# A change to a kernel

A Trainium2 kernel in Tile for eight cores. Each change is traced through the code before it is run; then its result is given, and at the end why.

## The inputs

From the reference program:

~~~python
D_MODEL = 1024
BATCH = 1
SEQ = 512
DEPTH = 2
GRID_W = 64
CTX_LEN = 256
RET_HEADS = 4
RET_DIM = 64
RET_W = RET_HEADS * RET_DIM
RET_CHUNK = 128
MLA_HEADS = 8
MLA_NOPE = 64
MLA_ROPE = 32
MLA_V = 64
MLA_Q_RANK = 256
MLA_KV_RANK = 128
MLA_W = MLA_HEADS * MLA_V
POOL_GROUPS = 4
POOL_WINDOWS = (2, 4, 8, 16)
POOL_W = D_MODEL - RET_W - MLA_W
POOL_GDIM = POOL_W // POOL_GROUPS
MIX_W = RET_W + MLA_W + POOL_W
IN_SIZES = (RET_W, RET_W, RET_W, RET_W, MLA_Q_RANK, MLA_KV_RANK, MLA_ROPE, POOL_W)
IN_W = sum(IN_SIZES)
D_FF = 4 * D_MODEL
Q_BLOCK = 128
ROPE_BASE = 10000.0
EPS = 1e-6
kernel_name = "hybrid_retention_mla_pool_dit"
_drawn_inputs = setup_float32
def setup_float32(seed: int = 0) -> dict:
    key = jax.random.key(0)
    ks = jax.random.split(key, 20)
    f32 = jnp.float32
    def nrm(k, shape, fan_in):
        return jax.random.normal(k, shape, f32) * (fan_in ** -0.5)
    def gain(k, shape):
        return 1.0 + 0.02 * jax.random.normal(k, shape, f32)
    base = 1.0 - 2.0 ** (-5.0 - jnp.arange(RET_HEADS, dtype=f32))
    logit = jnp.log(base) - jnp.log1p(-base)
    ret_decay_logit = jnp.broadcast_to(logit, (DEPTH, 2, RET_HEADS)) + 0.1 * jax.random.normal(ks[12], (DEPTH, 2, RET_HEADS), f32)
    return {
        "x": jax.random.normal(ks[0], (BATCH, SEQ, D_MODEL), f32),
        "c": jax.random.normal(ks[1], (BATCH, D_MODEL), f32),
        "ctx": jax.random.normal(ks[2], (BATCH, CTX_LEN, D_MODEL), f32),
        "c_ctx": jax.random.normal(ks[3], (D_MODEL,), f32),
        "w_ada": nrm(ks[4], (DEPTH, D_MODEL, 6 * D_MODEL), D_MODEL),
        "b_ada": 0.01 * jax.random.normal(ks[5], (DEPTH, 6 * D_MODEL), f32),
        "norm_mix": gain(ks[6], (DEPTH, D_MODEL)),
        "w_in": nrm(ks[7], (DEPTH, D_MODEL, IN_W), D_MODEL),
        "q_norm": gain(ks[8], (DEPTH, MLA_Q_RANK)),
        "w_uq": nrm(ks[9], (DEPTH, MLA_Q_RANK, MLA_HEADS * (MLA_NOPE + MLA_ROPE)), MLA_Q_RANK),
        "kv_norm": gain(ks[10], (DEPTH, MLA_KV_RANK)),
        "w_ukv": nrm(ks[11], (DEPTH, MLA_KV_RANK, MLA_HEADS * (MLA_NOPE + MLA_V)), MLA_KV_RANK),
        "ret_decay_logit": ret_decay_logit,
        "w_pool": nrm(ks[13], (DEPTH, POOL_GROUPS, POOL_GDIM, POOL_GDIM), POOL_GDIM),
        "pool_scale": 1.0 + 0.1 * jax.random.normal(ks[14], (DEPTH, POOL_W), f32),
        "w_out": nrm(ks[15], (DEPTH, MIX_W, D_MODEL), MIX_W),
        "norm_mlp": gain(ks[16], (DEPTH, D_MODEL)),
        "w_ff1": nrm(ks[17], (DEPTH, D_MODEL, D_FF), D_MODEL),
        "w_ff2": nrm(ks[18], (DEPTH, D_FF, D_MODEL), D_FF),
        "norm_final": gain(ks[19], (D_MODEL,)),
    }
def setup_float32(seed=0):
    import zlib
    import numpy as np
    out = dict(_drawn_inputs(seed))
    spreads = {}
    factors = {'norm_mix': 4.255, 'q_norm': 8.0, 'kv_norm': 8.0, 'norm_mlp': 2.839, 'norm_final': 2.899}
    for name, (base, spread) in spreads.items():
        noise = np.random.default_rng([zlib.crc32(name.encode()), seed]).standard_normal(out[name].shape)
        drawn = base * np.exp(spread * noise) if base else spread * noise
        out[name] = __import__('jax').numpy.asarray(drawn.astype(out[name].dtype))
    for name, factor in factors.items():
        out[name] = (out[name] * factor).astype(out[name].dtype)
    return out
def setup_inputs():
    return {k: jnp.asarray(v).astype(jnp.bfloat16) for k, v in setup_float32(0).items()}
~~~

## The kernel

This version passes the check below. Parts that the changes do not touch are left out, as marked.

~~~python
from contextlib import ExitStack
import numpy as np
import concourse.bass as bass
from concourse import mybir
from concourse.masks import make_identity
BF = mybir.dt.bfloat16
F32 = mybir.dt.float32
H16 = mybir.dt.float16
A = mybir.AluOpType
AF = mybir.ActivationFunctionType
X = mybir.AxisListType.X
EPS = 1e-6
def input_shard_spec():
    ax = ("core_a", "core_b", "hbm")
    return {
        "x": (None, ax, None),
        "ctx": (None, ax, None),
        "c": (None, ax),
        "c_ctx": (ax,),
        "w_ada": (None, ax, None),
        "w_ff1": (None, None, ax),
        "w_ff2": (None, ax, None),
    }
def _f16(a):
    return np.ascontiguousarray(a).astype(np.float16)
def _angles(dim):
    n = dim // 4
    inv = 10000.0 ** (-np.arange(n, dtype=np.float64) / n)
    t = np.arange(512)
    row, col = t // 64, t % 64
    return np.concatenate([row[:, None] * inv, col[:, None] * inv], axis=-1)
# ... lines 32 to 64 left out
def kernel(tc, ins, outs):
    nc = tc.nc
    t_fin, t_qk, t_q, t_kpe, t_perm, t_band = _tables()
    d_qk = nc.inline_tensor(t_qk, name="tab_qk")
    d_q = nc.inline_tensor(t_q, name="tab_q")
    d_kpe = nc.inline_tensor(t_kpe, name="tab_kpe")
    d_perm = nc.inline_tensor(t_perm, name="tab_perm")
    d_sel = nc.inline_tensor(_f16(t_fin[:, 0:240]), name="tab_sel")
    d_avg = nc.inline_tensor(np.ascontiguousarray(t_fin[:, 240:]), name="tab_avg")
    d_band = nc.inline_tensor(t_band, name="tab_band")
    base = np.zeros((8, 128, 2), np.float32)
    base[4:, :, 0] = 256.0
    base[4:, :, 1] = 128.0
    d_base = nc.inline_tensor(base, name="tab_base")
    es = ExitStack()
    sb = es.enter_context(tc.sbuf_pool(name="sb", bufs=1))
    psa = es.enter_context(tc.psum_pool(name="psa", bufs=2))
    psb = es.enter_context(tc.psum_pool(name="psb", bufs=4))
    V, S, T, G, SP = nc.vector, nc.scalar, nc.tensor, nc.gpsimd, nc.sync
    sync_dep = mybir.DependencyInfo(mybir.DependencyClass.Sync, mybir.DependencyReason.DATA)
    pid = nc.partition_id()
    hf = pid // 4
    hd = pid % 4
    def after(i, *deps):
        for d in deps:
            tc.add_manual_dep(i.ins, d.ins.name, sync_dep, reason="pace")
        return i
    WARM = {0: 1, 2: 1, 3: 5, 9: 2, 10: 2, 15: 1, 17: 1, 42: 2, 47: 1, 51: 9, 56: 7, 92: 2, 125: 7, 129: 6}
    nps = [0]
    def fill(t):
        for _ in range(WARM.get(nps[0], 0)):
            T.matmul(t[:, 0:512], lhsT=wz[:, 0:128], rhs=wz[:], start=True, stop=True)
        nps[0] += 1
        return t
    def pA():
        return fill(psa.tile([128, 1024], F32, name=f"pA{nps[0]}_", tag="A"))
    def pB():
        return fill(psb.tile([128, 512], F32, name=f"pB{nps[0]}_", tag="B"))
    def st(shape, dt, name, l=""):
        return sb.tile(shape, dt, name=f"{name}{l}", tag=name)
    es.enter_context(tc.manual_schedule())
    rows1 = sb.tile([128, 128], BF, name="rows1")
    rows2 = sb.tile([14, 128], BF, name="rows2")
    crow = sb.tile([2, 128], BF, name="crow")
    ada = sb.tile([128, 6144], BF, name="ada")
    xt = sb.tile([96, 1024], BF, name="xt")
    wAg = sb.tile([128, 8, 256], BF, name="wAg")
    wAc = sb.tile([128, 8, 416], BF, name="wAc")
    wB = sb.tile([128, 8, 256], BF, name="wB")
    wuq = sb.tile([128, 2, 128], BF, name="wuq")
    wukv = sb.tile([128, 128], BF, name="wukv")
    wout = sb.tile([128, 8, 1024], BF, name="wout")
    w1 = sb.tile([128, 8, 512], BF, name="w1")
    w2 = sb.tile([128, 4, 1024], BF, name="w2")
    tabqk = sb.tile([128, 1024], H16, name="tabqk")
    tabq = sb.tile([128, 512], H16, name="tabq")
    tabk = sb.tile([128, 64], H16, name="tabk")
    perm = sb.tile([128, 128], H16, name="perm")
    band = sb.tile([128, 1280], H16, name="band")
    hbase = sb.tile([128, 2], F32, name="hbase")
    dec = sb.tile([1, 16], BF, name="dec")
    pscale = sb.tile([128, 2], BF, name="pscale")
    wpool = sb.tile([64, 2, 64], BF, name="wpool")
    def win(l):
        return ins["w_in"][l].rearrange("(k p) n -> p k n", p=128)
    def load_wac(l, k0, k1):
        return SP.dma_start(out=wAc[:, k0:k1], in_=win(l)[:, k0:k1, 1024:1440])
    def load_wag(l):
        return SP.dma_start(out=wAg[:], in_=win(l)[:, :, 768:1024])
    def load_wb(l, c, src):
        return SP.dma_start(out=wB[:, :, c:c + 64], in_=win(l)[:, :, bass.ds(hd * 64 + src, 64)])
    def load_small(l):
        src = ins["w_uq"][l].rearrange("(k p) n -> p k n", p=128)
        a = SP.dma_start(out=wuq[:, :, 0:96], in_=src[:, :, bass.ds(pid * 96, 96)])
        b = SP.dma_start(out=wukv[:], in_=ins["w_ukv"][l, :, bass.ds(pid * 128, 128)])
        return a, b
    def load_wout(l, i):
        src = ins["w_out"][l]
        if i < 2:
            return SP.dma_start(out=wout[0:64, 4 * i:4 * i + 4, :], in_=src[256 + 256 * i:512 + 256 * i, :].rearrange("(r p) n -> p r n", p=64))
        off = hf * 768 if i == 2 else 768 - hf * 768
        return SP.dma_start(out=wout[64:128, 4 * i - 8:4 * i - 4, :], in_=src[bass.ds(off, 256), :].rearrange("(r p) n -> p r n", p=64))
    def load_w1(l, k0, k1):
        return SP.dma_start(out=w1[:, k0:k1, :], in_=ins["w_ff1"][l].rearrange("(k p) n -> p k n", p=128)[:, k0:k1, :])
    def load_w2(l, k0, k1):
        return SP.dma_start(out=w2[:, k0:k1, :], in_=ins["w_ff2"][l].rearrange("(k p) n -> p k n", p=128)[:, k0:k1, :])
    def load_ada(l, j0, j1):
        return SP.dma_start(out=ada[:, j0 * 1024:j1 * 1024], in_=ins["w_ada"][l, :, j0 * 1024:j1 * 1024])
    SP.dma_start(out=crow[0:1, :], in_=ins["c"][:, :])
    SP.dma_start(out=crow[1:2, :], in_=ins["c_ctx"][:].unsqueeze(0))
    load_ada(0, 0, 2)
    S.dma_start(out=xt[0:64, :], in_=ins["x"][0])
    S.dma_start(out=xt[64:96, :], in_=ins["ctx"][0])
    S.preload_act_table_set("natural_log_exp_and_others")
    SP.dma_start(out=hbase[:], in_=d_base[bass.ds(pid, 1)].rearrange("o p n -> (o p) n"))
    S.dma_start(out=dec[:], in_=ins["ret_decay_logit"][:, :, :].rearrange("l d h -> (l d h)").unsqueeze(0))
    SP.dma_start(out=rows1[0:96, :], in_=ins["b_ada"][:, :].rearrange("l (r p) -> (l r) p", p=128))
    SP.dma_start(out=rows1[96:112, :], in_=ins["norm_mix"][:, :].rearrange("l (r p) -> (l r) p", p=128))
    SP.dma_start(out=tabqk[:], in_=d_qk[:, :])
    load_wac(0, 0, 4)
    SP.dma_start(out=rows1[112:128, :], in_=ins["norm_mlp"][:, :].rearrange("l (r p) -> (l r) p", p=128))
    SP.dma_start(out=rows2[0:8, :], in_=ins["norm_final"][:].rearrange("(r p) -> r p", p=128))
    SP.dma_start(out=rows2[8:12, :], in_=ins["q_norm"][:, :].rearrange("l (r p) -> (l r) p", p=128))
    SP.dma_start(out=rows2[12:14, :], in_=ins["kv_norm"][:, :])
    ident = sb.tile([128, 128], BF, name="ident")
    make_identity(nc, ident[:])
    eps = sb.tile([128, 1], F32, name="eps")
    V.memset(eps[:], EPS)
    wz = sb.tile([128, 512], BF, name="wz")
    V.memset(wz[:], 0.0)
    ones = {}
    for n in (1024, 256, 128, 64):
        ones[n] = sb.tile([128, 128], BF, name=f"ones{n}")
        V.memset(ones[n][:], 1.0 / n)
    one_row = sb.tile([1, 128], BF, name="one_row")
    V.memset(one_row[:], 1.0)
    mxz = sb.tile([128, 6, 97], H16, name="mxz")
    vv = sb.tile([128, 6, 128], H16, name="vv")
    hL = sb.tile([128, 8, 512], H16, name="hL")
    hC = sb.tile([128, 8, 256], H16, name="hC")
    cL = sb.tile([128, 3, 512], H16, name="cL")
    cC = sb.tile([128, 3, 256], H16, name="cC")
    kf = sb.tile([128, 768], H16, name="kf")
    mixr = [sb.tile([128, 8, t], H16, name=f"mixr{t}") for t in (96, 64)]
    LATP = ((0, 3), (3, 6), (6, 8))
    CTXP = ((0, 4), (4, 8))
    ffrL = [sb.tile([128, 8, (b - a) * 64], H16, name=f"ffrL{a}") for a, b in LATP]
    ffrC = [sb.tile([128, 8, (b - a) * 32], H16, name=f"ffrC{a}") for a, b in CTXP]
    modg = [sb.tile([128, 8, n], F32, name=f"modg{i}") for i, n in enumerate((32, 64, 96))]
    ofin = [wout[:, j, :].rearrange("p (b c) -> p b c", b=8) for j in range(4)]
    shared = [hL[:], hC[:], cL[:], cC[:], kf[64:96], wout[:]] + [t[:] for t in mixr + ffrL + ffrC + modg]
    io = sb.tile([128, 1280], H16, name="io")
    G.iota(io[:, 0:1024].rearrange("p (a b) -> p a b", a=4), [[-128, 4], [1, 256]], base=0, channel_multiplier=-1, allow_small_or_imprecise_dtypes=True)
    G.iota(io[:, 1024:1280].rearrange("p (a b) -> p a b", a=2), [[-128, 2], [1, 128]], base=0, channel_multiplier=-1, allow_small_or_imprecise_dtypes=True)
    iof = sb.tile([128, 512], H16, name="iof")
    G.iota(iof[:].rearrange("p (a b) -> p a b", a=2), [[-128, 2], [1, 256]], base=256, channel_multiplier=-1, allow_small_or_imprecise_dtypes=True)
    iob = sb.tile([128, 512], H16, name="iob")
# ... lines 202 to 204 left out
    G.memset(vv[:, :, 64:128], 1.0)
    cc = es.enter_context(tc.collective(replica_groups=[list(range(8))], shared_outs=shared, sems=48))
    sems = list(cc.sems)
    def send(dst, src, repeat=None, rearrange=None, sync=None, sizes=None):
        s = sems.pop(0)
        inc = cc.remote_dma_broadcast_einops(dst, src, remote_sem=s, repeat=repeat, rearrange=rearrange, sizes=sizes)
        trig = cc.last_trigger
        cc.wait_inc(s, inc, acquire=[dst if sync is None else sync])
        return trig
    def send_tok(dst, src):
        n = dst.shape[2]
        return send(dst.rearrange("p k (r t) -> p k r t", r=8), src, repeat="R p k t -> S p k R t", sync=dst)
    pt = psb.tile([128, 144], BF, name="ptr", tag="B")
    T.transpose(pt[:, 142:144], crow[:], ident[0:2, 0:2])
    cT = sb.tile([128, 144], F32, name="cT")
    V.tensor_copy(cT[:, 142:144], pt[:, 142:144])
    nfin = cT[:, 128:136]
    sc = sb.tile([128, 2], F32, name="sc")
    S.activation(sc[:], cT[:, 142:144], AF.Exp, scale=-1.0)
    V.tensor_scalar(sc[:], sc[:], 1.0, None, A.add)
    V.reciprocal(sc[:], sc[:])
    scb = sb.tile([128, 2], H16, name="scb")
    V.tensor_tensor(scb[:], sc[:], cT[:, 142:144], A.mult)
    modf = [sb.tile([128, 6, 8, 2], F32, name=f"modf{l}") for l in range(2)]
    ms_inst = []
    def mods_send(j0, j1, dst):
        p = pB()
        n = (j1 - j0) * 16
        for m in range(j0 * 8, j1 * 8):
            o = (m - j0 * 8) * 2
            T.matmul(p[:, o:o + 2], lhsT=ada[:, m * 128:(m + 1) * 128], rhs=scb[:], start=True, stop=True)
        ms = st([128, n], F32, f"ms{n}")
        ms_inst.append(V.tensor_copy(ms[:], p[:, 0:n]))
        return send(dst[:], ms[:], repeat="R p f -> S p R f")
    def mods_recv(l, j0, j1, dst):
        n = (j1 - j0) * 16
        mv = modf[l][:, j0:j1].rearrange("p j k g -> p (j k g)")
        V.tensor_reduce(mv, dst[:].rearrange("p r c -> p c r"), axis=X, op=A.add)
        m3 = modf[l][:, j0:j1].rearrange("p j k g -> p (j k) g")
        bb = cT[:, 48 * l + j0 * 8:48 * l + j1 * 8].unsqueeze(2).to_broadcast([128, n // 2, 2])
        V.tensor_tensor(m3, m3, bb, A.add)
    def make_gain(l, j, c0, name):
        g = sb.tile([128, 8, 2], F32, name=name)
        nb = cT[:, c0:c0 + 8].unsqueeze(2).to_broadcast([128, 8, 2])
        V.scalar_tensor_tensor(g[:], modf[l][:, j], 1.0, nb, A.add, A.mult)
        return g
    TT = (64, 32)
    C0 = (0, 64)
    x = [sb.tile([128, 8, n], F32, name=f"x{n}") for n in TT]
    xg = [sb.tile([128, 8, n], F32, name=f"xg{n}") for n in TT]
    sq = [sb.tile([128, 8, n], BF, name=f"sq{n}") for n in TT]
    h = [sb.tile([128, 8, n], H16, name=f"h{n}") for n in TT]
    def build_lg():
        pd = pB()
        T.matmul(pd[:, 0:16], lhsT=one_row[:], rhs=dec[:], start=True, stop=True)
        V.tensor_copy(dsel[:].unsqueeze(2), pd[:, 0:16].rearrange("p (a h) -> p a h", h=4)[:, :, bass.ds(hd, 1)])
        S.activation(dab[:], dsel[:], AF.Abs)
        S.activation(dab[:], dab[:], AF.Exp, scale=-1.0)
        S.activation(dab[:], dab[:], AF.Ln, bias=1.0)
    def build_lg2():
        V.scalar_tensor_tensor(lg[:], dsel[:], 0.0, dab[:], A.min, A.subtract)
        V.tensor_scalar(nlg[:], lg[:], -1.0, None, A.mult)
        V.tensor_scalar(lgb[:], lg[:], hbase[:, 0:1], None, A.mult)
        lgb1 = lgb[:].rearrange("p (l d) -> p l d", d=2)[:, :, 1]
        V.tensor_scalar(lgb1, lgb1, -1.0, None, A.mult)
    dsel = sb.tile([128, 4], F32, name="dsel")
    dab = sb.tile([128, 4], F32, name="dab")
    lg = sb.tile([128, 4], F32, name="lg")
    nlg = sb.tile([128, 4], F32, name="nlg")
    lgb = sb.tile([128, 4], F32, name="lgb")
    dpos = sb.tile([128, 1280], H16, name="dpos")
    def build_pos(op, dst):
        for lo, hi, c in ((0, 1024, 0), (1024, 1280, 1)):
            V.tensor_scalar(dst[:, lo:hi], io[:, lo:hi], hbase[:, c:c + 1], 0.0, A.add, op)
    D = [sb.tile([128, 1792], H16, name="D")] * 2
    E1 = sb.tile([128, 1280], H16, name="E1")
    E2 = sb.tile([128, 1280], H16, name="E2")
    E3 = sb.tile([128, 1024], H16, name="E3")
    def decay_exp_a(l):
        n = 1280 if l == 0 else 1024
        S.activation(E1[:, 0:n], dpos[:, 0:n], AF.Exp, scale=lg[:, 2 * l:2 * l + 1])
        S.activation(E2[:, 0:n], io[:, 0:n], AF.Exp, scale=nlg[:, 2 * l + 1:2 * l + 2])
    def decay_exp_b(l):
        S.activation(E3[:, 0:512], iof[:], AF.Exp, scale=lg[:, 2 * l:2 * l + 1], bias=lgb[:, 2 * l:2 * l + 1])
        S.activation(E3[:, 512:1024], iob[:], AF.Exp, scale=lg[:, 2 * l + 1:2 * l + 2], bias=lgb[:, 2 * l + 1:2 * l + 2])
    def decay_mul(l):
        e = G
        e.tensor_tensor(D[l][:, 0:1024], E1[:, 0:1024], E2[:, 0:1024], A.mult)
        if l == 0:
            e.tensor_tensor(D[l][:, 1536:1792], E1[:, 1024:1280], E2[:, 1024:1280], A.mult)
    def decay_add(l):
        G.tensor_tensor(D[l][:, 1024:1536], E3[:, 0:512], E3[:, 512:1024], A.add)
    px = psb.tile([128, 8, 96], BF, name="px", tag="B")
    for k in range(8):
        T.transpose(px[:, k, :], xt[:, k * 128:(k + 1) * 128], ident[0:96, 0:96])
    for g in range(2):
        S.copy(x[g][:], px[:, :, C0[g]:C0[g] + TT[g]])
    for g in range(2):
        S.activation(sq[g][:], x[g][:], AF.Square)
    build_pos(A.max, dpos)
    mods_send(0, 2, modg[0])
    build_pos(A.min, io)
    build_lg()
    after(load_wac(0, 4, 8), ms_inst[0])
    load_wb(0, 0, 0)
    load_wb(0, 64, 256)
    SP.dma_start(out=tabk[64:128, :], in_=d_kpe[bass.ds(pid, 1)].rearrange("o p n -> (o p) n"))
    pn = pB()
    for g in range(2):
        for k in range(8):
            T.matmul(pn[:, C0[g]:C0[g] + TT[g]], lhsT=ones[1024][:], rhs=sq[g][:, k, :], start=k == 0, stop=k == 7)
    r0 = st([128, 96], F32, "rn")
    S.activation(r0[:], pn[:, 0:96], AF.Ln, bias=eps[:])
    S.activation(r0[:], r0[:], AF.Exp, scale=-0.5)
    build_lg2()
    T.transpose(pt[:, 0:128], rows1[:], ident[:])
    T.transpose(pt[:, 128:142], rows2[:], ident[0:14, 0:14])
    S.copy(cT[:, 0:142], pt[:, 0:142])
    for g in range(2):
        c = slice(C0[g], C0[g] + TT[g])
        V.tensor_tensor(xg[g][:], x[g][:], r0[:, c].unsqueeze(1).to_broadcast([128, 8, TT[g]]), A.mult)
    def norm_sq(g, k0, k1, gain, eng=None):
        S.activation(sq[g][:, k0:k1], x[g][:, k0:k1], AF.Square)
        (eng or V).tensor_tensor(xg[g][:, k0:k1], x[g][:, k0:k1], gain[:, k0:k1, g:g + 1].to_broadcast([128, k1 - k0, TT[g]]), A.mult)
    def norm_sum(pn, g, k0, k1, off=None):
        o = C0[g] if off is None else off
        for k in range(k0, k1):
            T.matmul(pn[:, o:o + TT[g]], lhsT=ones[1024][:], rhs=sq[g][:, k, :], start=k == 0, stop=k == 7)
    def norm_rstd(pn, g, off=None):
        o = C0[g] if off is None else off
        r = st([128, TT[g]], F32, f"rn{g}")
        S.activation(r[:], pn[:, o:o + TT[g]], AF.Ln, bias=eps[:])
        S.activation(r[:], r[:], AF.Exp, scale=-0.5)
        return r
    def norm_apply(r, g, k0, k1, shift):
        shp = [128, k1 - k0, TT[g]]
        V.tensor_tensor(xg[g][:, k0:k1], xg[g][:, k0:k1], r[:].unsqueeze(1).to_broadcast(shp), A.mult)
        V.tensor_tensor(h[g][:, k0:k1], xg[g][:, k0:k1], shift[:, k0:k1, g:g + 1].to_broadcast(shp), A.add)
        dst = (hL, hC)[g]
        return send_tok(dst[:, k0:k1], h[g][:, k0:k1])
    silug = sb.tile([128, 4, 96], H16, name="silug")
    def prep_weights(l):
        wk2 = st([128, 8, 64], BF, "wk2", l)
        V.tensor_copy(wk2[:, :, 0:32], wAc[:, :, 384:416])
        V.tensor_copy(wk2[:, :, 32:48], wAc[:, :, 400:416])
        V.tensor_copy(wk2[:, :, 48:64], wAc[:, :, 384:400])
        return wk2
    def prep_uq():
        V.tensor_copy(wuq[:, :, 96:112], wuq[:, :, 80:96])
        V.tensor_copy(wuq[:, :, 112:128], wuq[:, :, 64:80])
    def prep_vm(l):
        wvm = st([128, 8], F32, "wvm", l)
        V.tensor_reduce(wvm[:], wB[:, :, 128:192], axis=X, op=A.add)
        V.tensor_scalar(wvm[:], wvm[:], 1.0 / 64.0, None, A.mult)
        return wvm
    def prep_v(l, wvm, eng, mid=None):
        wvu = st([128, 8, 128], H16, "wvu", l)
        G.tensor_copy(wvu[:, :, 64:128], wB[:, :, 192:256])
        if mid:
            mid()
        eng.tensor_tensor(wvu[:, :, 0:64], wB[:, :, 128:192], wvm[:].unsqueeze(2).to_broadcast([128, 8, 64]), A.subtract)
        return wvu
    kt_inst = []
    wd = psa.tile([128, 1024], F32, name="wd", tag="A")
    def dum(n):
        for _ in range(n):
            T.matmul(wd[:, 0:512], lhsT=wz[:, 0:128], rhs=wz[:], start=True, stop=True)
    def own_mm(l, g, wk2):
        n = TT[g]
        ms = (2,) if l == 1 and g == 1 else (2, 0, 1)
# ... lines 375 to 385 left out
        for k in range(8):
            T.matmul(pk[0:64, 0:n], lhsT=wk2[:, k, :], rhs=h[g][:, k, :], start=k == 0, stop=k == 7)
        return n, ms, m0, sqc, pcv, pk
    def own_stage(l, g, wk2):
        return own_red(l, g, own_mm(l, g, wk2))
    def own_red(l, g, parts):
        n, ms, m0, sqc, pcv, pk = parts
# ... lines 393 to 405 left out
        q0 = 0 if m0 == 0 else 1
        S.activation(rc[:, q0:2], p2[:, 0:128].rearrange("p (m t) -> p m t", t=64)[:, q0:2, 0:n], AF.Ln, bias=eps[:])
        S.activation(rc[:, q0:2], rc[:, q0:2], AF.Exp, scale=-0.5)
        cn = st([128, 3, n], H16, f"cn{n}", l)
        for m in ms:
# ... lines 411 to 416 left out
    def gate_stage(l):
        pg = pB()
        for i in range(2):
            for g in range(2 - l):
                for k in range(8):
                    T.matmul(pg[:, i * 128 + C0[g]:i * 128 + C0[g] + TT[g]], lhsT=wAg[:, k, i * 128:i * 128 + 128], rhs=h[g][:, k, :], start=k == 0, stop=k == 7)
        Tq = 96 if l == 0 else 64
        pgv = pg[:, 0:256].rearrange("p (i t) -> p i t", t=128)[:, :, 0:Tq]
        sg_ = st([128, 2, 96], F32, "sg", l)
        sg = sg_[:, :, 0:Tq]
        S.activation(sg, pgv, AF.Exp, scale=-1.0)
        S.activation(sg, sg, AF.Ln, bias=1.0)
        S.activation(sg, sg, AF.Exp, scale=-1.0)
        sv = silug[64:128, :, 0:Tq].rearrange("p (i e) t -> p e i t", e=2)
        for e in range(2):
            V.tensor_tensor(sv[:, e], pgv[e * 64:e * 64 + 64], sg[e * 64:e * 64 + 64], A.mult)
# ... lines 433 to 435 left out
    def qk_lat(M, parts=((0, 8),), mid=None):
        l = M.l
        qk = pB()
        for i, (k0, k1) in enumerate(parts):
            if i:
                mid()
            for k in range(k0, k1):
                T.matmul(qk[:], lhsT=wB[:, k, 0:128], rhs=hL[:, k, :], start=k == 0, stop=k == 7)
        M.qks = st([128, 512], H16, "qks", l)
        S.copy(M.qks[:], qk[:])
        M.qh = st([64, 384], H16, "qh", l)
        M.kh = st([64, 768], H16, "kh", l)
    def qk_rope(M):
        pp = pB()
        T.matmul(pp[:], lhsT=perm[:], rhs=M.qks[:], start=True, stop=True)
        rt1 = st([128, 512], H16, "rt1", M.l)
        rt2 = st([128, 512], H16, "rt2", M.l)
        V.tensor_tensor(rt1[:], M.qks[:], tabqk[:, 0:512], A.mult)
        V.tensor_tensor(rt2[:], pp[:], tabqk[:, 512:1024], A.mult)
        V.tensor_tensor(M.qh[:, 0:256], rt1[0:64, bass.ds(hf * 256, 256)], rt2[0:64, bass.ds(hf * 256, 256)], A.add)
        V.tensor_tensor(M.kh[:, 0:512], rt1[64:128, :], rt2[64:128, :], A.add)
    def qk_ctx(M):
        qk = pB()
        for k in range(8):
            T.matmul(qk[:, 0:256], lhsT=wB[:, k, 0:128], rhs=hC[:, k, :], start=k == 0, stop=k == 7)
        S.copy(M.kh[:, 512:768], qk[64:128, 0:256])
        if M.l == 0:
            S.mul(M.qh[:, 256:384], qk[0:64, bass.ds(hf * 128, 128)], 0.125)
    def v_proj(M, t0, t1):
        vu = pB()
        for t in range(t0, t1):
            for k in range(8):
                lt = hL[:, k, t * 128:t * 128 + 128] if t < 4 else hC[:, k, t * 128 - 512:t * 128 - 384]
                T.matmul(vu[:, (t - t0) * 128:(t - t0) * 128 + 128], lhsT=lt, rhs=M.wvu[:, k, :], start=k == 0, stop=k == 7)
        S.copy(M.vus[:, t0:t1], vu[:, 0:(t1 - t0) * 128].rearrange("p (a b) -> p a b", b=128))
    def mla_lat(M):
        l = M.l
        qa = pB()
        for m in range(2):
            T.matmul(qa[:], lhsT=wuq[:, m, :], rhs=cL[:, m, :], start=m == 0, stop=m == 1)
        kn = pB()
        T.matmul(kn[0:64, :], lhsT=wukv[:, 0:64], rhs=cL[:, 2, :], start=True, stop=True)
        pv = pB()
        for t in range(4):
            T.matmul(pv[:, t * 64:t * 64 + 64], lhsT=cL[:, 2, t * 128:t * 128 + 128], rhs=wukv[:, 64:128], start=True, stop=True)
        M.qf = st([128, 768], H16, "qf", l)
        qt = st([128, 512], F32, "qt", l)
        S.mul(M.qf[0:64, 0:512], qa[0:64, :], qscale)
        V.tensor_tensor(qt[64:128, :], qa[64:128, :], tabq[64:128, :], A.mult)
        V.tensor_tensor(M.qf[64:96, 0:512], qt[64:96, :], qt[96:128, :], A.add)
        S.copy(kf[0:64, 0:512], kn[0:64, :])
        S.copy(vv[:, 0:4, 0:64], pv[:, 0:256].rearrange("p (a b) -> p a b", b=64))
    def mla_ctx(M):
        kn = pB()
        T.matmul(kn[0:64, 0:256], lhsT=wukv[:, 0:64], rhs=cC[:, 2, :], start=True, stop=True)
        S.copy(kf[0:64, 512:768], kn[0:64, 0:256])
        if M.l == 0:
            qa = pB()
            for m in range(2):
                T.matmul(qa[:, 0:256], lhsT=wuq[:, m, :], rhs=cC[:, m, :], start=m == 0, stop=m == 1)
            S.mul(M.qf[0:96, 512:768], qa[0:96, 0:256], qscale)
        pv = pB()
        for t in range(2):
            T.matmul(pv[:, t * 64:t * 64 + 64], lhsT=cC[:, 2, t * 128:t * 128 + 128], rhs=wukv[:, 64:128], start=True, stop=True)
        S.copy(vv[:, 4:6, 0:64], pv[:, 0:128].rearrange("p (a b) -> p a b", b=64))
    def pool_stage(M):
        l = M.l
        n = 384 if l == 0 else 256
        pp = pB()
        for t in range(4):
            T.matmul(pp[0:64, 0:256], lhsT=M.vus[:, t, 64:128], rhs=band[:, t * 256:t * 256 + 256], start=t == 0, stop=t == 3)
        if l == 0:
            for t in range(2):
                T.matmul(pp[0:64, 256:384], lhsT=M.vus[:, 4 + t, 64:128], rhs=band[:, 1024 + t * 128:1152 + t * 128], start=t == 0, stop=t == 1)
        pls = st([64, 384], H16, "pls", l)
        S.copy(pls[:, 0:n], pp[0:64, 0:n])
        M.pls = pls
    def pool_out(M):
        l = M.l
        n = 384 if l == 0 else 256
        py = pB()
        T.matmul(py[64:128, 0:n], lhsT=wpool[:, l, :], rhs=M.pls[:, 0:n], start=True, stop=True)
        V.tensor_scalar(M.mix[64:128, bass.ds(4 - hf * 4, 4), 0:64], py[64:128, 0:256].rearrange("p (r t) -> p r t", t=64), pscf[64:128, l:l + 1], None, A.mult)
        if l == 0:
            V.tensor_scalar(M.mix[64:128, bass.ds(4 - hf * 4, 4), 64:96], py[64:128, 256:384].rearrange("p (r t) -> p r t", t=32), pscf[64:128, l:l + 1], None, A.mult)
    def scores(M, t):
        s = pA()
        lq = M.qf[0:96, t * 128:t * 128 + 128]
        if t < 4:
            T.matmul(s[:, 0:512], lhsT=lq, rhs=kf[0:96, 0:512], start=True, stop=True)
            T.matmul(s[:, 512:768], lhsT=lq, rhs=kf[0:96, 512:768], start=True, stop=True)
        else:
            T.matmul(s[:, 0:256], lhsT=lq, rhs=kf[0:96, 512:768], start=True, stop=True)
        n = 768 if t < 4 else 256
        V.tensor_reduce(mxz[:, t, 96:97], s[:, 0:n], axis=X, op=A.max)
    def max_row(M, i):
        p = pB()
        for u in range(2):
            T.matmul(p[0:97, u * 128:u * 128 + 128], lhsT=mxz[:, 2 * i + u, :], rhs=ident[:], start=True, stop=True)
        S.mul(M.qf[96:97, i * 256:i * 256 + 256], p[96:97, 0:256], -1.0)
    def probs(M, i, jp):
        p = pB()
        for u in range(2):
            j = 2 * jp + u
            T.matmul(p[:, u * 256:u * 256 + 256], lhsT=kf[0:97, j * 128:j * 128 + 128], rhs=M.qf[0:97, i * 256:i * 256 + 256], start=True, stop=True)
        pv = p[:].rearrange("p (u q) -> p u q", u=2)
        if i < 2:
            S.activation(M.PT[i][:, 2 * jp:2 * jp + 2, :], pv, AF.Exp)
        else:
            S.activation(M.PTc[:], pv, AF.Exp)
    def pv_mm(M, i):
        po = M.pos[i] = (pA() if i < 2 else pB())[:, 0:256]
        if i < 2:
            for t in range(6):
                T.matmul(po, lhsT=vv[:, t, :], rhs=M.PT[i][:, t, :], start=t == 0, stop=t == 5)
        else:
            for t in range(2):
                T.matmul(po, lhsT=vv[:, 4 + t, :], rhs=M.PTc[:, t, :], start=t == 0, stop=t == 1)
    def pv_out(M, i):
        po = M.pos[i]
        rl = M.rl[i][64:128, :]
        S.activation(rl, po[64:128], AF.Ln)
        S.activation(rl, rl, AF.Exp, scale=-1.0)
        if i < 2:
            dst, n = M.mix[0:64, 4 * i:4 * i + 4, 0:64], 64
        else:
            dst, n = M.mix[0:64, :, 64:96], 32
        V.tensor_tensor(dst, po[0:64].rearrange("p (r t) -> p r t", t=n), rl.rearrange("p (r t) -> p r t", t=n), A.mult)
    def ret_scores(M, i):
        s = pB()
        if i < 3:
            for u in range(2):
                t = 2 * i + u
                T.matmul(s[:, u * 256:u * 256 + 256], lhsT=M.kh[:, t * 128:t * 128 + 128], rhs=M.qh[:, 0:256], start=True, stop=True)
            V.tensor_tensor(M.SA[:, i * 512:i * 512 + 512], s[:], D[M.l][:, i * 512:i * 512 + 512], A.mult)
        else:
            for u in range(2):
                T.matmul(s[:, u * 128:u * 128 + 128], lhsT=M.kh[:, 512 + u * 128:640 + u * 128], rhs=M.qh[:, 256:384], start=True, stop=True)
            V.tensor_tensor(M.SA[:, 1536:1792], s[:, 0:256], D[M.l][:, 1536:1792], A.mult)
    def ret_pv(M):
        L0 = M.l == 0
        M.pr = pr = pB()
        for t in range(6):
            T.matmul(pr[64:128, 0:256], lhsT=M.vus[:, t, 0:64], rhs=M.SA[:, t * 256:t * 256 + 256], start=t == 0, stop=t == 5)
        if L0:
            for t in range(2):
                T.matmul(pr[64:128, 256:384], lhsT=M.vus[:, 4 + t, 0:64], rhs=M.SA[:, 1536 + t * 128:1664 + t * 128], start=t == 0, stop=t == 1)
        n = 384 if L0 else 256
        M.sqr = st([128, 384], BF, "sqr", M.l)
        S.activation(M.sqr[64:128, 0:n], pr[64:128, 0:n], AF.Square)
    def ret_out(M):
        L0 = M.l == 0
        n = 384 if L0 else 256
        pw = pB()
        T.matmul(pw[64:128, 0:n], lhsT=ones[64][64:128, 0:64], rhs=M.sqr[64:128, 0:n], start=True, stop=True)
        rr = st([128, 384], F32, "rr", M.l)
        S.activation(rr[64:128, 0:n], pw[64:128, 0:n], AF.Ln, bias=eps[64:128])
        S.activation(rr[64:128, 0:n], rr[64:128, 0:n], AF.Exp, scale=-0.5)
        mix, pr = M.mix, M.pr
        V.tensor_tensor(mix[64:128, bass.ds(hf * 4, 4), 0:64], pr[64:128, 0:256].rearrange("p (r t) -> p r t", t=64), rr[64:128, 0:256].rearrange("p (r t) -> p r t", t=64), A.mult)
        if L0:
            V.tensor_tensor(mix[64:128, bass.ds(hf * 4, 4), 64:96], pr[64:128, 256:384].rearrange("p (r t) -> p r t", t=32), rr[64:128, 256:384].rearrange("p (r t) -> p r t", t=32), A.mult)
    def new_mix(l):
        M = Mix()
        M.l = l
        M.pos = {}
        M.mix = st([128, 8, 96 if l == 0 else 64], H16, f"mix{l}")
        M.vus = st([128, 6, 128], H16, "vus", l)
        M.PT = [st([128, 6, 256], H16, f"PT{i}", l) for i in range(2)]
        M.PTc = st([128, 2, 256], H16, "PTc", l) if l == 0 else None
        M.SA = st([128, 1792], H16, "SA", l)
        M.rl = [st([128, 256], F32, f"rl{i}", l) for i in range(3 - l)]
        return M
    def attend0(M, mods_a, mods_b):
        scores(M, 0)
        scores(M, 1)
        gate_stage(0)
        ret_scores(M, 0)
        v_proj(M, 0, 2)
        v_proj(M, 2, 4)
        max_row(M, 0)
        scores(M, 2)
        ret_scores(M, 1)
        qk_ctx(M)
        for jp in range(3):
            probs(M, 0, jp)
        scores(M, 3)
        v_proj(M, 4, 6)
        ret_scores(M, 2)
        ret_scores(M, 3)
        max_row(M, 1)
        scores(M, 4)
        scores(M, 5)
        for jp in range(3):
            probs(M, 1, jp)
        max_row(M, 2)
        ret_pv(M)
        mods_a()
        pool_stage(M)
        pv_mm(M, 0)
        probs(M, 2, 2)
        ret_out(M)
        pv_out(M, 0)
        pv_mm(M, 1)
        pool_out(M)
        pv_mm(M, 2)
        pv_out(M, 1)
        pv_out(M, 2)
        trig = send(mixr[0][:], M.mix[:], rearrange="R p S f -> S p R f")
        return trig, mods_b()
    def attend1(M):
        scores(M, 0)
        scores(M, 1)
        qk_ctx(M)
        max_row(M, 0)
        scores(M, 2)
        for jp in range(3):
            probs(M, 0, jp)
        scores(M, 3)
        ret_scores(M, 0)
        v_proj(M, 4, 6)
        max_row(M, 1)
        ret_scores(M, 1)
        for jp in range(3):
            probs(M, 1, jp)
        ret_scores(M, 2)
        pool_stage(M)
        pv_mm(M, 0)
        ret_pv(M)
        pv_out(M, 0)
        pool_out(M)
        pv_mm(M, 1)
        ret_out(M)
        pv_out(M, 1)
        return send(mixr[1][:], M.mix[:], rearrange="R p S f -> S p R f")
    def out_proj(l, gain2):
        L0 = l == 0
        Tq = 96 if L0 else 64
        gs = (0, 1) if L0 else (0,)
        mr = mixr[l]
        V.tensor_tensor(mr[64:128, bass.ds(hf * 4, 4), :], mr[64:128, bass.ds(hf * 4, 4), :], silug[64:128, :, 0:Tq], A.mult)
        pn = pA()
        def tail(mp):
            for g in gs:
                norm_sq(g, 2 * mp, 2 * mp + 2, gain2, G if mp < 3 else V)
                norm_sum(pn, g, 2 * mp, 2 * mp + 2, off=512 * g)
        for mp in range(4):
            po = pB()
            for u in range(2):
                m = 2 * mp + u
                for r in range(8):
                    T.matmul(po[:, u * 128:u * 128 + Tq], lhsT=wout[:, r, m * 128:m * 128 + 128], rhs=mr[:, r, :], start=r == 0, stop=r == 7)
            for g in gs:
                for u in range(2):
                    m = 2 * mp + u
                    V.scalar_tensor_tensor(x[g][:, m], po[:, u * 128 + C0[g]:u * 128 + C0[g] + TT[g]], modf[l][:, 2, m, g:g + 1], x[g][:, m], A.mult, A.add)
            if mp:
                tail(mp - 1)
        tail(3)
        r = norm_rstd(pn, 0)
        sh = modf[l][:, 3]
        for k in range(0, 8, 2):
            norm_apply(r, 0, k, k + 2, sh)
        if L0:
            r = norm_rstd(pn, 1, off=512)
            norm_apply(r, 1, 0, 8, sh)
    def relu2(act, m, c, p):
        S.activation(act[:, m, c], p, AF.Relu, scale=1.0 / 16.0)
        V.tensor_tensor(act[:, m, c], act[:, m, c], act[:, m, c], A.mult)
    def w1_piece(act, m, g):
        p = pB()
        n, src, c = (512, hL, slice(0, 512)) if g == 0 else (256, hC, slice(512, 768))
        for k in range(8):
            T.matmul(p[:, 0:n], lhsT=w1[:, k, m * 128:m * 128 + 128], rhs=src[:, k, :], start=k == 0, stop=k == 7)
        relu2(act, m, c, p[:, 0:n])
    def w1_lat(act):
        pa = pA()
        for k in range(8):
            for m in range(2):
                T.matmul(pa[:, m * 512:m * 512 + 512], lhsT=w1[:, k, m * 128:m * 128 + 128], rhs=hL[:, k, :], start=k == 0, stop=k == 7)
        for m in range(2):
            relu2(act, m, slice(0, 512), pa[:, m * 512:m * 512 + 512])
        w1_piece(act, 2, 0)
        w1_piece(act, 3, 0)
    def w2_piece(rhs, n, m, dst, scale, alt):
        p = pB()
        for k in range(4):
            T.matmul(p[:, 0:n], lhsT=w2[:, k, m * 128:m * 128 + 128], rhs=rhs(k), start=k == 0, stop=k == 3)
        pv = p[:, 0:n].rearrange("p (r t) -> p r t", r=8)
        if alt:
            V.tensor_scalar(dst, pv, scale, None, A.mult)
        else:
            S.activation(dst, pv, AF.Copy, scale=scale)
    def ff_send(dst, src):
        return send(dst, src.rearrange("p r m t -> p r (m t)"), rearrange="R p S f -> S p R f")
    def ff_reduce(fr, g, a, b, n, tok):
        pz = pA()
        for r in range(8):
            T.matmul(pz[:, 0:(b - a) * n], lhsT=ident[:], rhs=fr[:, r, :], start=r == 0, stop=r == 7)
        xv = x[g][:, a:b, tok:tok + n]
        V.tensor_tensor(xv, pz[:, 0:(b - a) * n].rearrange("p (m t) -> p m t", t=n), xv, A.add)
    def scale2(l):
        g2s = st([128, 8, 2], F32, "g2s", l)
        V.tensor_scalar(g2s[:], modf[l][:, 5], 256.0, None, A.mult)
        return g2s
    def ffn0(g2s, wk2):
# ... lines 742 to 744 left out
        M = new_mix(1)
        M.wvu = prep_v(1, prep_vm(1), V)
# ... lines 747 to 749 left out
        w1_piece(act, 0, 1)
        mods_recv(1, 0, 6, modg[2])
        gain = make_gain(1, 1, 104, "gain1_1")
        gain_2 = make_gain(1, 4, 120, "gain2_1")
# ... lines 754 to 756 left out
        for m in range(8):
            a, b = LATP[pi]
            w2_piece(lambda k: act[:, k, 0:512], 512, m, fsL[pi][:, :, m - a], g2s[:, m, 0:1], m % 2)
            if m == b - 1:
                trig_l = ff_send(ffrL[pi][:], fsL[pi][:])
                pi += 1
        after(load_wout(1, 0), trig_l)
        load_wout(1, 1)
        cin = lambda k: act[:, k, 512:768]
        def ctx_w2(m):
            q = m // 4
            w2_piece(cin, 256, m, fsC[q][:, :, m - 4 * q], g2s[:, m, 1:2], False)
            if m % 4 == 3:
                ff_send(ffrC[q][:], fsC[q][:])
# ... lines 771 to 791 left out
        for m in range(4, 8):
            ctx_w2(m)
        own_stage(1, 0, wk2)
        ff_reduce(ffrC[0], 1, 0, 4, 32, 0)
        norm_sq(1, 0, 4, gain)
        def mid():
            ff_reduce(ffrC[1], 1, 4, 8, 32, 0)
            norm_sum(pn, 1, 0, 4)
            norm_sq(1, 4, 8, gain)
# ... lines 801 to 803 left out
        norm_apply(r, 1, 0, 8, sh)
        mla_lat(M)
        trig = own_stage(1, 1, wk2)
        qk_rope(M)
        gate_stage(1)
        v_proj(M, 0, 2)
        v_proj(M, 2, 4)
        return M, trig, gain_2
    def ffn1():
        act = st([128, 4, 768], H16, "act", 1)
        def flip_a(src, name):
            tmp = sb.tile([128, 8, 16], F32, name=f"{name}f")
            V.tensor_copy(tmp[:], src)
            return tmp
        def flip_b(tmp, name):
            p = pB()
            T.transpose(p[:, 0:128], tmp[:].rearrange("p k t -> p (k t)"), ident32[:])
            dst = sb.tile([128, 128], F32, name=name)
            S.copy(dst[:], p[:, 0:128])
            return dst
        fsrc = [(x[0][:, :, 16 * j:16 * j + 16], f"xt{j}") for j in range(4)]
        fsrc += [(g2r[:].unsqueeze(2).to_broadcast([128, 8, 16]), "g2t"), (nfin.unsqueeze(2).to_broadcast([128, 8, 16]), "nft")]
        ftmp = [flip_a(*f) for f in fsrc]
        def relu1(m, p):
            av = act[:, m, 0:512]
            S.activation(av.rearrange("p (j s t) -> p s j t", j=4, s=8), p.rearrange("p (s j t) -> p s j t", s=8, j=4), AF.Relu, scale=1.0 / 16.0)
            V.tensor_tensor(av, av, av, A.mult)
        pa = pA()
# ... lines 832 to 843 left out
        fs = [sb.tile([128, 1024], H16, name=f"fsF{j}", tag=("fsL0", "fsL3", "fsL6", "fsC0")[j]) for j in range(4)]
        fr = [t[:].rearrange("p r f -> p (r f)")[:, 0:1024] for t in (ffrL[0], ffrL[1], ffrL[2], ffrC[0])]
        zs = {}
        def w2t(j, hh):
            p = pB()
            for k in range(4):
                T.matmul(p[:], lhsT=act[:, k, j * 128:j * 128 + 128], rhs=w2[:, k, hh * 512:hh * 512 + 512], start=k == 0, stop=k == 3)
            if hh == 0:
                S.copy(fs[j][:, 0:512], p[:])
            else:
                V.tensor_copy(fs[j][:, 512:1024], p[:])
                send(fr[j], fs[j][:], rearrange="R (S t) f -> S (R t) f", sizes={"t": 16})
# ... lines 856 to 868 left out
        def fin(j):
            z = pA()
            T.matmul(z[:, 0:1], lhsT=avg[:], rhs=zs[j][:], start=True, stop=True)
            r = st([128, 1], F32, f"rf{j}")
            S.activation(r[:], z[:, 0:1], AF.Ln, bias=eps[:])
            S.activation(r[:], r[:], AF.Exp, scale=-0.5)
            fo = st([128, 128], BF, f"fo{j}")
            V.tensor_scalar(fo[:], xt_[j][:], r[:], None, A.mult)
            send(ofin[j], fo[:], repeat="R (b t) c -> S (R t) b c", sizes={"t": 16})
# ... lines 878 to 880 left out
        w2t(1, 1)
        w2t(2, 0)
        red(0)
        w2t(2, 1)
        fin(0)
        w2t(3, 0)
        red(1)
        w2t(3, 1)
        fin(1)
        red(2)
        fin(2)
        red(3)
        fin(3)
        ov = outs[0][0].rearrange("(r j t) n -> j r t n", j=4, t=16)
        for j in range(4):
            eng = SP if j % 2 == 0 else S
            eng.dma_start(out=ov[j], in_=wout[:, j, :])
    pscf = sb.tile([128, 2], F32, name="pscf")
    mods_recv(0, 0, 2, modg[0])
    gain1 = make_gain(0, 1, 96, "gain1_0")
    trig_h = None
    for k0, k1, g in ((0, 4, 0), (4, 8, 0), (0, 8, 1)):
        shp = [128, k1 - k0, TT[g]]
        V.tensor_tensor(xg[g][:, k0:k1], xg[g][:, k0:k1], gain1[:, k0:k1, g:g + 1].to_broadcast(shp), A.mult)
        V.tensor_tensor(h[g][:, k0:k1], xg[g][:, k0:k1], modf[0][:, 0, k0:k1, g:g + 1].to_broadcast(shp), A.add)
        if g == 0:
            t_ = send_tok(hL[:, k0:k1], h[0][:, k0:k1])
            trig_h = trig_h or t_
    decay_exp_a(0)
    decay_mul(0)
    wk2 = prep_weights(0)
    after(load_small(0)[0], trig_h)
    SP.dma_start(out=tabq[64:128, :], in_=d_q[:, :])
    SP.dma_start(out=perm[:], in_=d_perm[:, :])
    trig_c = own_stage(0, 0, wk2)
    own_stage(0, 1, wk2)
    send_tok(hC[:], h[1][:])
    after(load_wb(0, 128, 512), trig_c)
    load_wb(0, 192, 1440)
    load_wag(0)
    prep_uq()
    M = new_mix(0)
    decay_exp_b(0)
    decay_add(0)
    qk_lat(M)
    qk_rope(M)
    mla_lat(M)
    M.wvu = prep_v(0, prep_vm(0), G)
    mla_ctx(M)
    load_ada(0, 2, 4)
    load_ada(0, 4, 6)
    SP.dma_start(out=band[:], in_=d_band[bass.ds(pid, 1)].rearrange("o p n -> (o p) n"))
    for l in range(2):
        SP.dma_start(out=pscale[64:128, l:l + 1], in_=ins["pool_scale"][l, bass.ds(hd * 64, 64)].unsqueeze(1))
        SP.dma_start(out=wpool[:, l, :], in_=ins["w_pool"][l, bass.ds(hd, 1)].rearrange("o p n -> (o p) n"))
    for i in range(4):
        load_wout(0, i)
    load_wac(1, 0, 8)
    sel = sb.tile([128, 240], H16, name="sel")
    avg = sb.tile([128, 128], F32, name="avg")
    ident32 = sb.tile([128, 128], F32, name="ident32")
    def mods_a():
        V.tensor_copy(pscf[64:128, :], pscale[64:128, :])
        mods_send(2, 6, modg[1])
        for k in range(2):
            load_w1(0, 4 * k, 4 * k + 4)
    def mods_b():
        mods_recv(0, 2, 6, modg[1])
        return make_gain(0, 4, 112, "gain2_0")
    trig_mix, gain2 = attend0(M, mods_a, mods_b)
    after(load_ada(1, 0, 6), trig_mix)
    load_small(1)
    load_wb(1, 0, 0)
    load_wb(1, 64, 256)
    load_wb(1, 128, 512)
    load_wb(1, 192, 1440)
    load_wag(1)
    out_proj(0, gain2)
    trig_h2 = cc.last_trigger
    mods_send(0, 6, modg[2])
    after(load_w2(0, 0, 2), trig_h2)
    SP.dma_start(out=sel[:], in_=d_sel[:, :])
    SP.dma_start(out=avg[:], in_=d_avg[:, :])
    G.tensor_copy(ident32[:], ident[:])
    load_w2(0, 2, 4)
    wk2 = prep_weights(1)
    prep_uq()
    M, trig, gain2 = ffn0(scale2(0), wk2)
    after(load_w1(1, 0, 8), trig)
    load_wout(1, 2)
    load_wout(1, 3)
    load_w2(1, 0, 4)
    mla_ctx(M)
    attend1(M)
    g2r = sb.tile([128, 8], F32, name="g2r")
    V.tensor_scalar(g2r[:], modf[1][:, 5, :, 0], 256.0, None, A.mult)
    out_proj(1, gain2)
    ffn1()
    es.close()
~~~

## The check

Each version is built for the chip and then run in the instruction-level simulator with its race detector on. The run must end, and the outputs must be finite and agree with the reference within bounds. A version can fail by a data race, a semaphore race, a deadlock, NaN or inf, wrong values, a read of memory that it has not written, or a refusal by the build. The simulator fills memory that was never written with NaN and refuses most reads of bytes that still belong to an earlier tile. Tile gives a tile its slot at its first write; tiles of one tag take their slots in the order in which the code first writes them, while other ready work may be reordered; a deadlock over slots is found when the kernel is built. The race detector takes semaphore waits and drains, with what follows from them, as order. Queue order serves between TensorE's matmuls and transposes, except in the row-tile case below; on another engine it does not order a compute instruction's write after an earlier compute instruction's read, whatever the distance. It also counts as data races, when nothing orders them, two engines on one PSUM bank and 32-partition quadrant, reads included; two matmuls from different row tiles of one tiling mode into one bank and quadrant; and two Pool instructions in which different Q7 cores both read or both write the same 16 partitions, the cores being counted from each operand's start partition. A wait on an engine's compute instruction covers its earlier compute instructions. Most reads of SBUF or PSUM bytes last written under another tensor's name are refused, padding included.

## Change 1, to the kernel above

~~~diff
--- before.py
+++ after.py
@@ -89,7 +89,7 @@
         for d in deps:
             tc.add_manual_dep(i.ins, d.ins.name, sync_dep, reason="pace")
         return i
-    WARM = {0: 1, 2: 1, 3: 5, 9: 2, 10: 2, 15: 1, 17: 1, 42: 2, 47: 1, 51: 9, 56: 7, 92: 2, 125: 7, 129: 6}
+    WARM = {0: 1, 3: 5, 9: 2, 15: 1, 17: 1, 51: 9, 56: 7, 92: 2, 125: 7, 129: 6}
     nps = [0]
     def fill(t):
         for _ in range(WARM.get(nps[0], 0)):
@@ -156,12 +156,12 @@
     S.dma_start(out=xt[0:64, :], in_=ins["x"][0])
     S.dma_start(out=xt[64:96, :], in_=ins["ctx"][0])
     S.preload_act_table_set("natural_log_exp_and_others")
+    SP.dma_start(out=tabqk[:], in_=d_qk[:, :])
+    S.dma_start(out=dec[:], in_=ins["ret_decay_logit"][:, :, :].rearrange("l d h -> (l d h)").unsqueeze(0))
     SP.dma_start(out=hbase[:], in_=d_base[bass.ds(pid, 1)].rearrange("o p n -> (o p) n"))
-    S.dma_start(out=dec[:], in_=ins["ret_decay_logit"][:, :, :].rearrange("l d h -> (l d h)").unsqueeze(0))
+    load_wac(0, 0, 4)
     SP.dma_start(out=rows1[0:96, :], in_=ins["b_ada"][:, :].rearrange("l (r p) -> (l r) p", p=128))
     SP.dma_start(out=rows1[96:112, :], in_=ins["norm_mix"][:, :].rearrange("l (r p) -> (l r) p", p=128))
-    SP.dma_start(out=tabqk[:], in_=d_qk[:, :])
-    load_wac(0, 0, 4)
     SP.dma_start(out=rows1[112:128, :], in_=ins["norm_mlp"][:, :].rearrange("l (r p) -> (l r) p", p=128))
     SP.dma_start(out=rows2[0:8, :], in_=ins["norm_final"][:].rearrange("(r p) -> r p", p=128))
     SP.dma_start(out=rows2[8:12, :], in_=ins["q_norm"][:, :].rearrange("l (r p) -> (l r) p", p=128))
@@ -301,10 +301,11 @@
         S.copy(x[g][:], px[:, :, C0[g]:C0[g] + TT[g]])
     for g in range(2):
         S.activation(sq[g][:], x[g][:], AF.Square)
+    mods_send(0, 2, modg[0])
+    build_lg()
     build_pos(A.max, dpos)
-    mods_send(0, 2, modg[0])
     build_pos(A.min, io)
-    build_lg()
+    build_lg2()
     after(load_wac(0, 4, 8), ms_inst[0])
     load_wb(0, 0, 0)
     load_wb(0, 64, 256)
@@ -316,7 +317,6 @@
     r0 = st([128, 96], F32, "rn")
     S.activation(r0[:], pn[:, 0:96], AF.Ln, bias=eps[:])
     S.activation(r0[:], r0[:], AF.Exp, scale=-0.5)
-    build_lg2()
     T.transpose(pt[:, 0:128], rows1[:], ident[:])
     T.transpose(pt[:, 128:142], rows2[:], ident[0:14, 0:14])
     S.copy(cT[:, 0:142], pt[:, 0:142])
@@ -514,6 +514,8 @@
         l = M.l
         n = 384 if l == 0 else 256
         py = pB()
+        if l == 0:
+            V.tensor_copy(pscf[64:128, :], pscale[64:128, :])
         T.matmul(py[64:128, 0:n], lhsT=wpool[:, l, :], rhs=M.pls[:, 0:n], start=True, stop=True)
         V.tensor_scalar(M.mix[64:128, bass.ds(4 - hf * 4, 4), 0:64], py[64:128, 0:256].rearrange("p (r t) -> p r t", t=64), pscf[64:128, l:l + 1], None, A.mult)
         if l == 0:
@@ -554,8 +556,7 @@
     def pv_out(M, i):
         po = M.pos[i]
         rl = M.rl[i][64:128, :]
-        S.activation(rl, po[64:128], AF.Ln)
-        S.activation(rl, rl, AF.Exp, scale=-1.0)
+        V.reciprocal(rl, po[64:128])
         if i < 2:
             dst, n = M.mix[0:64, 4 * i:4 * i + 4, 0:64], 64
         else:
@@ -612,14 +613,13 @@
         gate_stage(0)
         ret_scores(M, 0)
         v_proj(M, 0, 2)
-        v_proj(M, 2, 4)
         max_row(M, 0)
         scores(M, 2)
-        ret_scores(M, 1)
-        qk_ctx(M)
+        v_proj(M, 2, 4)
         for jp in range(3):
             probs(M, 0, jp)
         scores(M, 3)
+        ret_scores(M, 1)
         v_proj(M, 4, 6)
         ret_scores(M, 2)
         ret_scores(M, 3)
@@ -630,16 +630,16 @@
             probs(M, 1, jp)
         max_row(M, 2)
         ret_pv(M)
-        mods_a()
-        pool_stage(M)
         pv_mm(M, 0)
         probs(M, 2, 2)
+        pv_out(M, 0)
+        pool_stage(M)
         ret_out(M)
-        pv_out(M, 0)
         pv_mm(M, 1)
+        pv_out(M, 1)
+        pv_mm(M, 2)
         pool_out(M)
-        pv_mm(M, 2)
-        pv_out(M, 1)
+        mods_a()
         pv_out(M, 2)
         trig = send(mixr[0][:], M.mix[:], rearrange="R p S f -> S p R f")
         return trig, mods_b()
@@ -903,12 +903,13 @@
         shp = [128, k1 - k0, TT[g]]
         V.tensor_tensor(xg[g][:, k0:k1], xg[g][:, k0:k1], gain1[:, k0:k1, g:g + 1].to_broadcast(shp), A.mult)
         V.tensor_tensor(h[g][:, k0:k1], xg[g][:, k0:k1], modf[0][:, 0, k0:k1, g:g + 1].to_broadcast(shp), A.add)
+        if k0 == 4:
+            wk2 = prep_weights(0)
         if g == 0:
             t_ = send_tok(hL[:, k0:k1], h[0][:, k0:k1])
             trig_h = trig_h or t_
     decay_exp_a(0)
     decay_mul(0)
-    wk2 = prep_weights(0)
     after(load_small(0)[0], trig_h)
     SP.dma_start(out=tabq[64:128, :], in_=d_q[:, :])
     SP.dma_start(out=perm[:], in_=d_perm[:, :])
@@ -923,9 +924,10 @@
     decay_exp_b(0)
     decay_add(0)
     qk_lat(M)
+    mla_lat(M)
     qk_rope(M)
-    mla_lat(M)
     M.wvu = prep_v(0, prep_vm(0), G)
+    qk_ctx(M)
     mla_ctx(M)
     load_ada(0, 2, 4)
     load_ada(0, 4, 6)
@@ -940,7 +942,6 @@
     avg = sb.tile([128, 128], F32, name="avg")
     ident32 = sb.tile([128, 128], F32, name="ident32")
     def mods_a():
-        V.tensor_copy(pscf[64:128, :], pscale[64:128, :])
         mods_send(2, 6, modg[1])
         for k in range(2):
             load_w1(0, 4 * k, 4 * k + 4)
@@ -949,16 +950,16 @@
         return make_gain(0, 4, 112, "gain2_0")
     trig_mix, gain2 = attend0(M, mods_a, mods_b)
     after(load_ada(1, 0, 6), trig_mix)
+    out_proj(0, gain2)
+    trig_h2 = cc.last_trigger
+    mods_send(0, 6, modg[2])
+    after(load_wb(1, 128, 512), trig_h2)
+    load_wb(1, 192, 1440)
+    load_w2(0, 0, 2)
     load_small(1)
     load_wb(1, 0, 0)
     load_wb(1, 64, 256)
-    load_wb(1, 128, 512)
-    load_wb(1, 192, 1440)
     load_wag(1)
-    out_proj(0, gain2)
-    trig_h2 = cc.last_trigger
-    mods_send(0, 6, modg[2])
-    after(load_w2(0, 0, 2), trig_h2)
     SP.dma_start(out=sel[:], in_=d_sel[:, :])
     SP.dma_start(out=avg[:], in_=d_avg[:, :])
     G.tensor_copy(ident32[:], ident[:])
~~~

### Trace

**Step 1. Hunks in order.**
- H1: `WARM` loses keys 2, 10, 42, 47. This changes the dummy matmuls into PSUM tiles of tags A and B.
- - H2: the loads of `tabqk`, `hbase`, `wAc[:, 0:4]` change order on the SP queue; the line of `dec`, on the Activation queue, moves among them without changing that queue's order.
- H3/H4: `mods_send(0, 2, ...)` and `build_lg` move before both `build_pos` calls, and `build_lg2` moves before the norm sum. Touched: `modg[0]`, `dsel`, `dab`, `lg`, `nlg`, `lgb`, `io`, `dpos`.
- H5/H10: the `pscf` copy moves from `mods_a` into `pool_out` for layer 0.
- H6: `pv_out` replaces Ln and Exp by `V.reciprocal(rl, po[64:128])`.
- H7/H8: `attend0` is reordered, `qk_ctx` leaves it, and `mods_a` goes late. Touched: tags A and B, `vus`, `SA`, `mix0`.
- H9: `prep_weights(0)` moves into the modulation loop; `mla_lat` goes before `qk_rope`; `qk_ctx` goes before `mla_ctx`.
- H11: the layer-1 loads of `wB`, `wuq`, `wukv`, `wAg` and the first half of `w2` go after `out_proj(0)`.

**Step 2. H1.** Does any reader need columns that only a fill wrote? Tile numbers come from `nps`. Number 0 is the `mods_send` tile, 1 is `pd`, 2 is `pn`. `pn` gets columns 0:64 and 64:96 by matmuls with `start=k == 0`, and r0 reads 0:96. Numbers 3 to 8 fall to the own stages, whose body is partly left out. If each takes three, `qk_lat` is 9. Old number 10 was then `pp`, and new 10 is `qa`, whose 512 columns and 128 rows are all written. Old 42 was `mods_a` and old 47 was `pv_mm(1)`; both changed numbers.

For new 42 to 49 the order is `pv_mm(0)`, probs, pool, `pw`, `pv_mm(1)`, `pv_mm(2)`, `py`, mods. Each reader stays in what its matmuls wrote: `po` 0:256, `pw[64:128, 0:384]`, `py[64:128, 0:384]`, mods 0:64. The total to `out_proj` is unchanged, because `qk_ctx` still takes one tile, so later keys keep their tiles. A fill uses `start=True`, and the next group's first matmul also has it. By the Trainium skill's PSUM page that clears the bank's bits and overwrites, so the zeros cannot leak. The fill uses the full array, so it is not another row tile of the same mode.

**Step 3. H2.** Are the moved loads still before every reader? `tabqk` is read in `qk_rope`, `hbase` in `build_pos` and `build_lg2`, `dec` in `build_lg`, and `wAc` in `prep_weights` and the own stage. All are traced after the loads, so Tile's read-after-write waits apply. No destination changes.

**Step 4. H3/H4.** `build_pos` works in place on its second call: `dst = io`. Does `dpos` still see the raw `io`? The order is `build_pos(A.max, dpos)` and then `build_pos(A.min, io)`, so it does. `build_lg2` needs `dsel` and `dab`, which `build_lg` writes just above, and `hbase[:, 0:1]`, loaded in H2. `lg` is read first by `decay_exp_a(0)`, far later. The tag B order stays `pt`, `px`, mods, `pd`, `pn`. The fifth needs a release, and `S.copy(x[g]...)` from `px` stands earlier on ScalarE with no dependence on `pn`. No cycle.

**Step 5. H5/H10.** Who writes `pscf` before its first read? `V.tensor_copy(pscf[64:128, :], pscale[64:128, :])` writes both columns directly before the `tensor_scalar` that reads `pscf[64:128, l:l + 1]`. Layer 1 reads column 1, already written. Both `pscale` columns are loaded for partitions 64:128 before `attend0`, and `pscf` is bound before `pool_out` is called.

**Step 6. H6.** Legality: one PSUM input, fp32 output into SBUF at partition 64, both allowed for VectorE. Value: `vv[:, :, 64:128]` is 1.0, so `po[64:128]` holds the softmax sum on each of 64 rows. Its scores had the row maximum subtracted through row 96, so it is near 1 or more and the reciprocal is finite. exp(-ln s) equals 1/s. The following multiply takes `po[0:64]` from PSUM and `rl` from SBUF, so it has only one SBUF tensor input. Only VectorE now reads `po`, which removes a second-engine bank access.

**Step 7. H9, first part.** `prep_weights(0)` now blocks VectorE until `wAc` is whole. Can its load wait on something behind it? `load_wac(0, 4, 8)` waits for `ms_inst[0]`, which is earlier on VectorE. The SP entries ahead of it are plain loads. `trig_h` concerns a later load and the first half send, which needs only `h[0][:, 0:4]`. `wk2` is bound in the trip k0 = 4, before `own_stage`.

**Step 8. H9, second part.** `mla_lat` takes `qa`, `kn`, `pv` while `qk` is held, and then `pp` needs a fifth slot. `qk` is freed by `S.copy(M.qks...)`, earlier on ScalarE than the `mla_lat` evacuations. `cL` comes from `own_stage(0, 0)`, sent before on every core.

The add of `qt[64:96]` and `qt[96:128]` has inputs in two quadrants, and its new neighbour is `rt1`, with two SBUF inputs. Can the pair hang? `rt1` starts in quadrant 0 while the last SBUF input and output started in quadrant 2. It is therefore a held instruction in the skill's VectorE page, and the hazard is not exposed. `qk_ctx` writes `kh[:, 512:768]` and `qh[:, 256:384]` after `qk_lat` made both tiles; `ret_scores(2)` and `(3)` read them later. Its input `hC` was sent before.

**Step 9. H7/H8 slots.** Tag B, four slots. First trips: gate, `ret_scores(0)`, `v_proj(0,2)`, `max_row(0)`, then `v_proj(2,4)` takes the fifth. The gate tile is freed by the `sv` multiplies, earlier on VectorE, which need only earlier ScalarE work. Middle: three probs, freed by ScalarE in order. End: `pr` lives from `ret_pv` to `ret_out`, beside probs, `pp` and `pw`, four at most. Afterwards `pv_mm(2)` is held until `pv_out(2)`, beside `py` and the mods tile, three. Tag A: `pv_out(0)` precedes `pv_mm(1)`, so even one free slot suffices. No cycle.

**Step 10. H7/H8 data.** Is `mix0` complete at the send? `pv_out(0)`, `(1)` and `(2)` fill rows 0:64; `ret_out` and `pool_out` fill the two halves of rows 64:128, ctx columns included. All precede `send`. `vus` 0:6 is complete before `ret_pv` and `pool_stage`. All `hL` and `hC` readers feed the mix through `vus`, `kh` or `qh`, so another core's `out_proj` write, which needs this mix, stays ordered behind them. `mods_send(2, 6)` still pops its semaphore before the mix send, alike on all cores, and `mods_b` receives after.

**Step 11. H11.** `load_ada(1, 0, 6)` keeps its place before `mods_send(0, 6)`. The rest precede `prep_uq`, `prep_vm(1)` and `gate_stage(1)`. Their old readers, layer 0 projections, are traced before. `trig_h2` is captured before `mods_send`, and `out_proj(0)` reads none of the delayed buffers, so SP waiting for it closes no loop. Part of `ffn0` is left out, but it is called after all these loads.

**Step 12. Weighing.** No fault has followed. The riskiest new access is `qk_ctx` before `attend0` with `mla_lat` ahead of `qk_rope`. It is closed by the `S.copy(M.qks[:], qk[:])` release and by the earlier `hC` send. The forecast is that the version passes.

Verdict before the run: it passes the check (chance of passing: 88 in 100).

### Result

The version passed the check.

## Why change 1 passed

A near version read memory that it had not written, or went out of bounds:

~~~text
concourse.bass_interp.WorkerFailure: Worker process crashed during simulation: 1 (exit code 1), 2 (exit code 1), 3 (exit code 1), 4 (exit code 1), 5 (exit code 1), 6 (exit code 1), 7 (exit code 1), 8 (exit code 1)
Worker 1 raised RuntimeError: Attempt to read data for sbuf tensor pscf_309 (id: 82) accessed memory that's uninitialized
(The other workers' errors are in this exception's `raised`, and on stderr.)
~~~

From that version to this one:

~~~diff
--- before.py
+++ after.py
@@ -515,4 +515,6 @@
         n = 384 if l == 0 else 256
         py = pB()
+        if l == 0:
+            V.tensor_copy(pscf[64:128, :], pscale[64:128, :])
         T.matmul(py[64:128, 0:n], lhsT=wpool[:, l, :], rhs=M.pls[:, 0:n], start=True, stop=True)
         V.tensor_scalar(M.mix[64:128, bass.ds(4 - hf * 4, 4), 0:64], py[64:128, 0:256].rearrange("p (r t) -> p r t", t=64), pscf[64:128, l:l + 1], None, A.mult)
@@ -941,5 +943,4 @@
     ident32 = sb.tile([128, 128], F32, name="ident32")
     def mods_a():
-        V.tensor_copy(pscf[64:128, :], pscale[64:128, :])
         mods_send(2, 6, modg[1])
         for k in range(2):
~~~

The easiest place to break was `pscf`. Change 1 moves `mods_a()` in `attend0` behind `pool_out(M)`. In the kernel before it, `mods_a()` ran right after `ret_pv(M)`, so its `V.tensor_copy(pscf[64:128, :], pscale[64:128, :])` came before the `tensor_scalar` in `pool_out` that takes `pscf[64:128, l:l + 1]`.

The near version has the new call order but still keeps that copy in `mods_a`. The scale operand is therefore read in layer 0 before anything has written it. Tile orders accesses only as the code traces them, and no earlier write exists to wait for. The message names it: "sbuf tensor pscf_309 ... accessed memory that's uninitialized". The rule that decides is that check of the simulator, stated in the message. All eight workers crashed; the one printed error, worker 1's, names this tensor.

The passing version puts the copy into `pool_out` under `if l == 0:`, before the reader, with only a matmul between the two. It writes both columns, so layer 1 finds column 1 already filled, and both `pscale` columns are loaded before `attend0` is called. Partitions 0 to 63 of `pscf` are never written, and no printed line reads them.

The trace in hindsight. The forecast was right. These two statements of the trace are false, and neither bears on the result. Step 4 says that `lg` is read first by `decay_exp_a(0)`, but `build_lg2` itself reads it to compute `nlg` and `lgb`; those reads are traced after the write of `lg`, so the order holds. Step 1 lists the first half of `w2` among the loads that move after `out_proj(0)`, where it already stood; on the SP queue it now goes ahead of `load_small(1)`, `load_wb(1, 0, 0)`, `load_wb(1, 64, 256)` and `load_wag(1)`, and it loses its own `after`. Step 5 decided it: it found the copy "directly before the `tensor_scalar`" that reads it and both columns written. Step 12 names `qk_ctx` and `mla_lat` as the riskiest access, whereas the near run broke at `pscf`. Step 2 rests on a guess where it says "if each takes three", since part of `own_mm` and `own_red` is left out; from there its tiles 42 to 49 recount correctly. Step 11 rests partly on the left-out part of `ffn0`. The pass settles the doubts over slots in the build and over data order in the simulator. The held-instruction argument of step 8 about a VectorE hang on the chip was not run there and stays open.

To carry over. When a helper call is moved later in a schedule, list every small side write inside it, such as a scale copy, and check that each one still precedes its first reader at the new place.
